# A change to a kernel

A Trainium2 kernel in raw Bass. Each change is traced through the code before it is run; then its result is given, and at the end why.

## The inputs

From the reference program:

~~~python
D_MODEL = 2048
BATCH = 1
SEQ = 256
DEPTH = 1
MEM_LEN = 256
ROPE_THETA = 500000.0
EPS = 1e-6
Q_BLOCK = 128
NEG = -1e30
NSA_HEADS = 16
NSA_KV_HEADS = 4
NSA_HPG = NSA_HEADS // NSA_KV_HEADS
NSA_DK = 96
NSA_DV = 64
NSA_ROT = NSA_DK // 4
CMP_BLOCK = 32
CMP_STRIDE = 16
SEL_BLOCK = 64
SEL_TOPK = 16
WINDOW = 512
MLA_HEADS = 16
MLA_NOPE = 64
MLA_ROPE = 32
MLA_DV = 64
MLA_Q_RANK = 512
MLA_KV_RANK = 256
XA_HEADS = 4
XA_DIM = 128
D_FF = 4 * D_MODEL
SPLITS = (NSA_HEADS * NSA_DK,
          NSA_KV_HEADS * NSA_DK, NSA_KV_HEADS * NSA_DV,
          NSA_KV_HEADS * NSA_DK, NSA_KV_HEADS * NSA_DV,
          NSA_KV_HEADS * NSA_DK, NSA_KV_HEADS * NSA_DV,
          NSA_HEADS * 3,
          MLA_Q_RANK, MLA_KV_RANK, MLA_ROPE,
          D_MODEL, D_MODEL)
D_IN = (NSA_HEADS * NSA_DK + 3 * NSA_KV_HEADS * (NSA_DK + NSA_DV) + NSA_HEADS * 3
        + MLA_Q_RANK + MLA_KV_RANK + MLA_ROPE + 2 * D_MODEL)
PLE_DIM = 256
HEAD_DIM = 128
ATTN_HEADS = 8
def setup_inputs(seed=0):
    out = dict(first_inputs(seed))
    for name, value in second_inputs(seed + 1).items():
        if name != "x":
            out[name + "_2"] = value
    return out
def setup_inputs(seed=0):
    import zlib
    import numpy as np
    out = dict(_drawn_inputs(seed))
    spreads = {}
    factors = {'g_mix': 7.244,
     'cmp_pos_k': 8.0,
     'cmp_pos_v': 8.0,
     'mla_g_q': 8.0,
     'mla_g_kv': 8.0,
     'g_xattn': 8.0,
     'g_mem': 8.0,
     'g_mlp': 2.667,
     'q_norm_2': 8.0,
     'k_norm_2': 8.0,
     'g_ret_2': 3.051,
     'g_ple_2': 22.522,
     'b_ple_gate_2': 200.0}
    for name, (base, spread) in spreads.items():
        noise = np.random.default_rng([zlib.crc32(name.encode()), seed]).standard_normal(out[name].shape)
        drawn = base * np.exp(spread * noise) if base else spread * noise
        out[name] = __import__('jax').numpy.asarray(drawn.astype(out[name].dtype))
    for name, factor in factors.items():
        out[name] = (out[name] * factor).astype(out[name].dtype)
    return out
~~~

## The kernel

This version passes the check below. Parts that the changes do not touch are left out, as marked.

~~~python
from contextlib import ExitStack
import numpy as np
import concourse.bass as bass
from concourse import mybir
F32 = mybir.dt.float32
F32R = mybir.dt.float32r
BF16 = mybir.dt.bfloat16
ALU = mybir.AluOpType
ACT = mybir.ActivationFunctionType
AX = mybir.AxisListType
ds = bass.ds
P = 128
SEQ = 256
TT = SEQ // P
D = 2048
KT = D // P
COLS = 512
GKT = 4
# ... lines 19 to 23 left out
HEADS, KVH, DK, DV = 16, 4, 96, 64
HPG = HEADS // KVH
# ... lines 26 to 34 left out
QR, KVR, ROPE = 512, 256, 32
O_CKV = O_CQ + QR
O_KR = O_CKV + KVR
QKV = O_KR + ROPE
O_GA, O_GB = QKV, QKV + D
ROTA = DK // 4
NOPE = 64
CB, CS = 32, 16
NC = (SEQ - CB) // CS + 1
# ... lines 44 to 50 left out
CAUSAL = 3 * P
CONST = {}
# ... lines 53 to 82 left out
    seen = (np.arange(NC) * CS + CB - 1)[None, None, :] <= (
        np.arange(TT)[None, :, None] * P + np.arange(P)[:, None, None])
# ... lines 85 to 88 left out
    for name, (at, n) in CONST.items():
# ... lines 90 to 94 left out
    for tq, tk in ((0, 0), (1, 0), (1, 1)):
# ... lines 96 to 101 left out
    for name, (at, n) in CONST2.items():
# ... lines 103 to 109 left out
    def loop(self, n, body, first=0):
        for i in range(n):
            body(first + i)
def plan_items():
    items = []
    def add(kind, **what):
# ... lines 116 to 118 left out
        items.append(dict(kind=kind, n=n, p=p, u=u, **what))
        return n
    groups = [("nsa", g) for g in range(KVH)] + [("mla", g) for g in range(HEADS // 4)]
    def preps(i):
        if i >= len(groups):
            return []
        kind, g = groups[i]
        return [("q", kind, g, i % 2), ("k", kind, g, i % 2)]
    for what, kind, g, slot in preps(0):
        last = add("prep", what=what, fam=kind, g=g, slot=slot)
    for i, (kind, g) in enumerate(groups):
        nxt, need = preps(i + 1), last + 1
# ... lines 131 to 137 left out
        for j, (pair, br) in enumerate(todo):
# ... lines 139 to 146 left out
VHEAD = {"nsa": DV, "mla": DV}
BLOCKS = {f: ((0, 0), (1, 0), (1, 1)) for f in ("nsa", "mla")}
BLOCKS2 = BLOCKS["mla"]
KC_AT, KS_AT, KW_AT = 1, 16, 16 + SEQ
def score_cols(it, t):
    if it["fam"] == "nsa" and it["br"] == 1:
        return ((16, 16 + P), (32 + P, 32 + 3 * P))[t]
    bs = [b for b, (tq, _) in enumerate(BLOCKS[it["fam"]]) if tq == t]
    return bs[0] * P, (bs[-1] + 1) * P
def build(nc, a, out):
    items, calls = plan_items()
    total = 469
    ctx = ExitStack()
    with ctx:
        base = -(-nc.sbuf_base // 64) * 64
        KB = 1024
        def sb(name, shape, dtype, at):
            assert at % 4 == 0
            return nc.alloc_sbuf_tensor_at(name, shape, dtype, offset=base + at)
# ... lines 166 to 168 left out
        A_AT, B_AT, H_AT, W_AT = 64 * KB, 96 * KB, 128 * KB, 144 * KB
        ahi = sb("ahi", [P, KT, SEQ], F32R, A_AT)
        alo = sb("alo", [P, KT, SEQ], F32R, A_AT + 16 * KB)
        bhi = sb("bhi", [P, KT, SEQ], F32R, B_AT)
        blo = sb("blo", [P, KT, SEQ], F32R, B_AT + 16 * KB)
        h = sb("h", [P, TT, D], F32, H_AT)
        qkv = sb("qkv", [P, TT, QKV], F32, W_AT)
        P_AT = W_AT + 34464
        prob = sb("prob", [P, 2, 2, CAUSAL], F32, P_AT)
        probT = sb("probT", [P, 2, 2, CAUSAL], F32, P_AT + 6 * KB)
        qm = sb("qm", [P, TT, HEADS * DK], F32, P_AT + 12 * KB)
        C_AT = P_AT + 24 * KB
        chi = sb("chi", [P, 6, SEQ], F32R, H_AT)
# ... lines 182 to 190 stand in the diff
        k1T = sb("k1T", [DK, KVH, SEQ], F32, B_AT + 20 * KB)
        k2T = sb("k2T", [DK, KVH, SEQ], F32, B_AT + 24 * KB)
        w1v = sb("w1v", [DV, CB, DV], F32, P_AT + 12 * KB)
        w2k = sb("w2k", [DK, DK], F32, P_AT)
        w2v = sb("w2v", [DV, DV], F32, P_AT + 512)
# ... lines 196 to 231 left out
        def sc(name, shape, dtype=F32, parts=P):
            n = int(np.prod(shape)) * (2 if dtype == BF16 else 4)
            at = C_AT + small[0]
# ... lines 235 to 246 left out
        gsig = sc("gsig", [TT, HEADS, 3])
        kccT = sc("kccT", [NB4], parts=DK)
        negmax = sc("negmax", [2, 4])
# ... lines 250 to 261 stand in the diff
        junk = sc("junk", [COLS], BF16)
        qss = sc("qss", [2, TT * H2])
        qrs = sc("qrs", [3, TT * H2])
        def const(name):
            at, n = CONST[name]
            return con[:, at:at + n]
        def const2(name):
            at, n = CONST2[name]
            return con2[:, at:at + n]
        ident = const("ident")
        acc = [ctx.enter_context(nc.psum_tensor(f"acc{s}", [P, 2 * COLS], F32)) for s in range(2)]
        tb = [ctx.enter_context(nc.psum_tensor(f"tb{s}", [P, 2 * COLS], F32)) for s in range(2)]
        def sem(name):
            return ctx.enter_context(nc.semaphore(name))
        x_in = [sem(f"x_in{n}") for n in range(4)]
        first_in = [sem(f"first_in{k}") for k in range(GKT - 1)]
        warm, first_turn, first_whi, first_wlo, first_ahi, first_lo = map(sem, ("warm", "first_turn", "first_whi", "first_wlo", "first_ahi", "first_lo"))
        half_done, half_logit, half_sig, half_ready = map(sem, (
            "half_done", "half_logit", "half_sig", "half_ready"))
        const_in, gmix_in, gains_in, cmpw_in, h_in, mem_in = map(sem, (
            "const_in", "gmix_in", "gains_in", "cmpw_in", "h_in", "mem_in"))
        gfin_in, con2_in, ple_in, out_done, setup = map(sem, (
            "gfin_in", "con2_in", "ple_in", "out_done", "setup"))
        raw_in = [sem(f"raw_in{s}") for s in range(RAW)]
        w_hi, w_lo, mm_done = sem("w_hi"), sem("w_lo"), sem("mm_done")
        acc_free = [sem(f"acc_free{s}") for s in range(2)]
        turn_ready, turn_hi, turned = sem("turn_ready"), sem("turn_hi"), sem("turned")
        small_ready = sem("small_ready")
        ssq_done, var_ready, rstd_ready = sem("ssq_done"), sem("var_ready"), sem("rstd_ready")
        h_ready = sem("h_ready")
        hid_ready = sem("hid_ready")
        a_link, v_link = sem("a_link"), sem("v_link")
        cmp_t, cmp_pos, cmp_h, cmp_in, cmp_th, cmp_g, cmp_o, cmp_end = map(sem, (
            "cmp_t", "cmp_pos", "cmp_h", "cmp_in", "cmp_th", "cmp_g", "cmp_o", "cmp_end"))
        mla_ready, gsig_ready = sem("mla_ready"), sem("gsig_ready")
        front, prep_done, exp_done = sem("front"), sem("prep_done"), sem("exp_done")
        cmp_mask, cmp_sub, cmp_exp = sem("cmp_mask"), sem("cmp_sub"), sem("cmp_exp")
        cmp_p, cmp_pt, cmp_pts, cmp_pv, cmp_done = map(sem, (
# ... lines 300 to 305 stand in the diff
        fill_free, gate_b0 = sem("fill_free"), sem("gate_b0")
        mm_half, w_hi_half = sem("mm_half"), sem("w_hi_half")
        xa_front, xa_prep, xa_max, xa_exp, xa_pt, xa_pts, xa_ptv, xa_v, xa_pv, xa_o = map(sem, (
            "xa_front", "xa_prep", "xa_max", "xa_exp", "xa_pt", "xa_pts", "xa_ptv", "xa_v", "xa_pv", "xa_o"))
        mo_turn, mo_heads, mo_front, mo_max, mo_exp, mo_pt, mo_pts, mo_ptv, mo_pv, mo_o = map(sem, (
            "mo_turn", "mo_heads", "mo_front", "mo_max", "mo_exp", "mo_pt", "mo_pts", "mo_ptv", "mo_pv", "mo_o"))
        re_turn, re_heads, re_front, re_dec, re_pv, re_o = map(sem, (
# ... lines 313 to 334 left out
        G_FILL, G_XV, FILL_KT, FILL_COLS = 43, 111, 8, 256
        FILL_UNITS = 2 * KT
        ga0 = qkv[:, :, O_CQ:O_CQ + COLS]
        gb0 = qkv[:, :, O_KC:O_KC + COLS]
# ... lines 339 to 350 stand in the diff
                for _ in range(FILL[m]):
                    seen += 1
                    if seen % FILL_KT == 0:
                        at[m] = seen // FILL_KT
            return at
        FILL_ENDS = fill_ends()
        def fronts(m):
            return sum(it["kind"] != "cmp" for it in items[:m + 1])
        DEPTH = 3
# ... lines 360 to 373 left out
        def v2(ap):
            return ap.rearrange("p (t n) -> p t n", t=2)
        @block.sync
        def _(sp):
# ... lines 378 to 415 left out
            def gates(i):
                at, at_a, at_b = i * COLS - COLS, i * COLS + (O_GA - COLS), i * COLS + (O_GB - COLS)
# ... lines 418 to 470 left out
        def _(pool):
            with nc.allow_non_contiguous_dma(reason="small rows"):
# ... lines 473 to 479 left out
                pool.dma_start(prow[:, 0:DK], a["cmp_pos_k"]).then_inc(gains_in, 16)
                pool.dma_start(prow[:, DK:DK + DV], a["cmp_pos_v"]).then_inc(gains_in, 16)
                pool.wait_ge(mm_done, 12)
                pool.dma_start(w1k[:, :, :], a["cmp_w1_k"].rearrange("(j d) n -> d j n", d=DK)).then_inc(cmpw_in, 16)
                pool.dma_start(w1v[:, :, :], a["cmp_w1_v"].rearrange("(j d) n -> d j n", d=DV)).then_inc(cmpw_in, 16)
                pool.dma_start(w2k[:, :], a["cmp_w2_k"]).then_inc(cmpw_in, 16)
# ... lines 486 to 492 stand in the diff
                               ).then_inc(gfin_in, 16)
                pool.wait_ge(mm_done, 247)
                pool.dma_start(con2[:, :], a["const2"]).then_inc(con2_in, 16)
                for n, g in enumerate(("q_norm_2", "k_norm_2")):
                    pool.dma_start(qkg[:, n, :], a[g].rearrange("(a n) -> a n", a=1).to_broadcast([P, D2])
# ... lines 498 to 503 left out
        def _(pe):
            w = Walk()
            def turn(srcs, wait=None, into=None):
                if wait:
                    wait()
                if w.n["turn"] >= 2:
                    pe.wait_ge(turned, w.val("turn", -1))
                for n, src in enumerate(srcs):
                    last = nc.tensor.transpose((into or tb[w.n["turn"] % 2])[:, n * P:(n + 1) * P], src, ident)
                last.then_inc(turn_ready, 1)
                w.n["turn"] += 1
            def pieces(src, c0, n=GKT):
                return [src[:, t, c0 + k * P:c0 + (k + 1) * P] for k in range(n) for t in range(TT)]
# ... lines 517 to 534 left out
            def chunk(hi, lo, kts=KT, kt0=0, cols=COLS, hook=None, need=(), groups=None, head=None):
                groups = groups or max(1, kts // GKT)
                gk = kts // groups
                fresh()
                hooks = hook if isinstance(hook, dict) else {groups // 2: hook} if hook else {}
                for j in range(groups):
                    if j in hooks:
                        hooks[j]()
                    if j in need:
                        pe.wait_ge(turned, w.val("turn", -need[j] if isinstance(need, dict) else 0))
                    pe.wait_ge(w_hi, w.val("group", 1))
                    products(w.n["chunk"], 0, cols, *(head if head and j == 0 else (hi, lo)),
                             [kt0 + j * gk + k for k in range(gk)], w.n["group"] % SPLIT, 0, cols, j == 0, j == groups - 1,
                             between=lambda: pe.wait_ge(w_lo, w.val("group", 1))).then_inc(mm_done, 1)
                    w.n["group"] += 1
                w.n["chunk"] += 1
            AHEAD = {0: 2, 1: 1, 2: 1, 3: 0}
# ... lines 552 to 666 left out
            def value_of(it, hd, t):
                f, g = it["fam"], it["g"]
                if f == "nsa":
                    o = (O_VS if it["br"] == 1 else O_VW) + g * DV
                    return qkv[:, t, o:o + DV]
                return vm[:, t, hd * DV:(hd + 1) * DV]
            filled = [0]
            def fill(n):
                for u in range(filled[0], filled[0] + n):
                    if u == KT:
                        pe.wait_ge(fill_free, 1)
                    unit(u, G_FILL, tb[1][:, COLS:2 * COLS], ahi, alo)
                filled[0] += n
            def unit(u, g0, into, act_hi, act_lo):
# ... lines 681 to 685 left out
                for t in range(TT):
                    o = into[:, t * FILL_COLS:(t + 1) * FILL_COLS]
                    hi, lo = (x[:, kt, t * P:(t + 1) * P] for x in (act_hi, act_lo))
                    nc.tensor.matmul(o, hi, whi[:, g % SPLIT, wc], start=kt == 0 and t == 0, stop=False,
                                     skip_group_check=True)
                    nc.tensor.matmul(o, hi, wlo[:, g % SPLIT, wc], start=False, stop=False, skip_group_check=True)
                    last = nc.tensor.matmul(o, lo, whi[:, g % SPLIT, wc], start=False, stop=kt == KT - 1,
                                            skip_group_check=True)
# ... lines 694 to 696 left out
            def attend(ready):
                ms = list(calls[0])
# ... lines 699 to 701 left out
                def front_of(m):
# ... lines 703 to 718 left out
                    else:
                        pe.wait_ge(prep_done, it["need"])
# ... lines 721 to 723 left out
                        for n in range(2):
# ... lines 725 to 729 left out
                            for t in range(TT):
                                at, end = score_cols(it, t)
                                nk = end - at
                                if it["br"] == 1:
                                    at, nk = at - NC, nk + NC
# ... lines 735 to 739 left out
                    last.then_inc(front, 1)
                def middle_of(m):
# ... lines 742 to 748 stand in the diff
                        if items[m - 1]["kind"] == "cmp":
                            pe.wait_ge(cmp_pts, items[m - 1]["n"] + 1)
                        for n in range(2):
                            for b in range(len(BLOCKS[it["fam"]])):
# ... lines 753 to 755 left out
                    elif it["kind"] == "cmp":
                        pe.wait_ge(cmp_p, it["n"] + 1)
                        pe.wait_ge(pts_done, it["p"])
                        pe.wait_ge(ptv_done, it["p"])
                        for t in range(TT):
                            last = nc.tensor.transpose(tb[0][:, t * COLS + CAUSAL:(t + 1) * COLS],
                                                       pc[:, t, :, :].rearrange("p h c -> p (h c)"), ident)
                        last.then_inc(cmp_pt, 1)
                def end_of(m):
# ... lines 765 to 793 stand in the diff
                    if m <= ms[-1]:
                        front_of(m)
                    if ms[0] <= m - deep:
                        end_of(m - deep)
                    if ms[0] <= m - deep + 1 <= ms[-1]:
                        middle_of(m - deep + 1)
# ... lines 800 to 807 stand in the diff
                    if c is not None:
                        taken_by(pe, c)
                    if extra:
                        pe.wait_ge(*extra)
                turn(pieces(src, n * COLS), wait)
            def gates(i, last=False):
                mixed_turn = lambda n: (lambda: turn_chunk(mixed, n, C_MIX + 4 * n + 1)) if last else None
                chunk(ahi, alo)
# ... lines 816 to 828 stand in the diff
            chunk(mhi, mlo, hook=lambda: (turn_chunk(memt, 0, extra=(mem_in, 16)), turn_chunk(memt, 1)))
            chunk(mhi, mlo, hook=lambda: (turn_chunk(memt, 2), turn_chunk(memt, 3)))
            chunk(mhi, mlo, hook=lambda: (turn_chunk(h, 0, C_OUT), turn_chunk(h, 1, C_OUT + 1)))
            chunk(bhi, blo, hook=lambda: (turn_chunk(h, 2, C_OUT + 2), turn_chunk(h, 3, C_OUT + 3)), need=(0,))
            def x_heads(src, into):
# ... lines 834 to 837 left out
            def x_scores(pair, into):
                for n in range(2):
                    hd = 2 * pair + n
# ... lines 841 to 852 left out
            def x_values(pair, into):
# ... lines 854 to 856 left out
                for n in range(2):
                    hd = 2 * pair + n
# ... lines 859 to 874 left out
            def x_turn_out(pair):
                turn(pieces(ox, 2 * pair * P, 2), lambda: pe.wait_ge(xa_o, pair + 1),
                     into=tb[1][:, pair * COLS:(pair + 1) * COLS])
# ... lines 878 to 1075 left out
        def _(act):
# ... lines 1077 to 1088 left out
            def block_of(n, hook=None, ev=None, early=False):
                def out():
                    act.wait_ge(mm_done, w.val("used", n))
                    ev()
                hooks = hook if isinstance(hook, dict) else {n // 2: hook} if hook else {}
                for j in range(n + 1):
                    if j in hooks:
                        hooks[j]()
                    if early and j == n - 1:
                        out()
                    if j < n:
                        conv(1)
                if ev and not early:
                    out()
                w.n["used"] += n
                w.n["chunk"] += 1
# ... lines 1105 to 1114 left out
            def turn(hi, kt0, n=GKT, g=None, src=None):
                act.wait_ge(turn_ready, w.val("turn", 1))
                src = src or tb[w.n["turn"] % 2]
                if g is None:
                    last = nc.scalar.activation(hi[:, kt0:kt0 + n, :].rearrange("p k n -> p (k n)"),
                                                src[:, 0:n * SEQ], ACT.Copy)
                else:
                    for k in range(n):
                        last = nc.scalar.activation(hi[:, kt0 + k, :], src[:, k * SEQ:(k + 1) * SEQ], ACT.Copy,
                                                    scale=g[:, k:k + 1])
                last.then_inc(turn_hi, 1)
                w.n["turn"] += 1
# ... lines 1127 to 1192 left out
            block_of(4, {1: lambda: (turn(chi, 0, 4, gT2[:, 0:4]), latent_squares(O_CQ, QR, R_CQ, 7)),
                         2: lambda: (turn(chi, 4, 2, gT2[:, 4:6]), latent_squares(O_CKV, KVR, R_CKV, 8)),
                         3: lambda: (root(R_CQ), root(R_CKV))},
                     ev=lambda: take(lambda t: ga0[:, t, :], ACT.Sigmoid, R_X))
# ... lines 1197 to 1210 left out
            def fill_out(half):
                act.wait_ge(mm_done, G_FILL + 2 * half + 2)
# ... lines 1213 to 1216 left out
                last.then_inc(fill_free, 1)
            def conv_half(half):
# ... lines 1219 to 1222 left out
                nc.scalar.activation(whi[:, g % SPLIT, part], raw[:, g % RAW, part], ACT.Copy
                                     ).then_inc(w_hi if half else w_hi_half, 1)
                w.n["group"] += half
            def fill_step(m):
                if m - 1 in FILL_ENDS:
                    if FILL_ENDS[m - 1] == 2:
                        fill_out(0)
# ... lines 1230 to 1239 stand in the diff
                        nc.scalar.activation(probT[:, p % 2, 0, :], tb[0][:, 0:len(BLOCKS[f]) * P],
                                             ACT.Copy).then_inc(pts_done, 1)
                    if m not in calls[0]:
# ... lines 1243 to 1246 left out
                    if it["kind"] == "prep":
# ... lines 1248 to 1258 left out
                        nc.scalar.activation((qT if it["what"] == "q" else kT)[0:d, it["slot"], k0:k0 + n],
                                             s[0:d, 0:n], ACT.Copy, scale=scale).then_inc(prep_done, 1)
                    elif it["kind"] == "cmp":
                        act.wait_ge(cmp_sub, it["n"] + 1)
                        nc.scalar.activation(pc_s[:, :, :, :], pc_s[:, :, :, :], ACT.Exp).then_inc(cmp_exp, 1)
                    elif it["kind"] == "attn":
                        act.wait_ge(max_done, it["n"] + 1)
                        p = it["p"]
                        for n in range(2):
                            for t in range(TT):
                                bs = [b for b, (tq, _) in enumerate(BLOCKS[f]) if tq == t]
                                at, end = bs[0] * P, (bs[-1] + 1) * P
                                c0, c1 = score_cols(it, t)
                                last = nc.scalar.activation(
                                    prob[:, p % 2, n, at:end], s[:, n * COLS + c0:n * COLS + c1], ACT.Exp,
# ... lines 1274 to 1279 stand in the diff
                mixed_turn = lambda n: (lambda: turn(mhi, 4 * n)) if last else None
# ... lines 1281 to 1295 stand in the diff
                turn(bhi, 4 * n, g=gain("g_mem")[:, 4 * n:4 * n + 4])
                squares(memt, R_MEM, n)
# ... lines 1298 to 1302 left out
            block_of(4, lambda: (xa_turn(2), xa_turn(3), root(R_XA)),
                     ev=lambda: take(lambda t: kvx[:, t, col(0)], r=R_MEM))
            def x_heads(n, dst, src, scale):
                act.wait_ge(xa_front, n)
                nc.scalar.activation(dst[:, 0, :], src[:, :], ACT.Copy, scale=scale).then_inc(xa_prep, 1)
# ... lines 1308 to 1316 left out
            def x_probs(pair, s):
                act.wait_ge(xa_pt, pair + 1)
                nc.scalar.activation(probTx[:, pair, 0, :], s[:, 0:COLS], ACT.Copy).then_inc(xa_pts, 1)
# ... lines 1320 to 1327 left out
            block_of(4, {3: lambda: x_heads(1, kTx, tb[0], 1.0)},
                     ev=lambda: take(lambda t: qx[:, t, :], r=R_XA), early=True)
# ... lines 1330 to 1451 left out
        def _(dve):
            w = Walk()
            V = nc.vector
            def link(ins):
                ins.then_inc(v_link, 1)
                w.n["link"] += 1
            def linked():
                dve.wait_ge(v_link, w.val("link"))
# ... lines 1460 to 1469 left out
            def block_of(n, hook=None, ev=None, early=False):
                def out():
                    dve.wait_ge(mm_done, w.val("used", n))
                    c = w.n["chunk"]
                    ev(acc[c % 2], acc_free[c % 2])
                hooks = hook if isinstance(hook, dict) else {n // 2: hook} if hook else {}
                for j in range(n + 1):
                    if j in hooks:
                        hooks[j]()
                    if early and j == n - 1:
                        out()
                    if j < n:
                        conv(1)
                if ev and not early:
                    out()
                w.n["used"] += n
                w.n["chunk"] += 1
            def turn(hi, lo, kt0, n=GKT, g=None, src=None):
                dve.wait_ge(turn_hi, w.val("turn", 1))
                src = src or tb[w.n["turn"] % 2]
                if g is None:
                    flat = lambda x: x[:, kt0:kt0 + n, :].rearrange("p k n -> p (k n)")
                    last = V.tensor_tensor(flat(lo), src[:, 0:n * SEQ], flat(hi).bitcast(F32), ALU.subtract)
                else:
                    for k in range(n):
                        last = V.scalar_tensor_tensor(lo[:, kt0 + k, :], src[:, k * SEQ:(k + 1) * SEQ],
                                                      g[:, k:k + 1], hi[:, kt0 + k, :].bitcast(F32),
                                                      ALU.mult, ALU.subtract)
                last.then_inc(turned, 1)
                w.n["turn"] += 1
# ... lines 1500 to 1568 left out
            half = ROTA // 2
# ... lines 1570 to 1631 left out
            def query_latent_rope(t):
# ... lines 1633 to 1635 left out
                c_, s_ = (cs[n][:, t:t + 1, :].to_broadcast([P, HEADS, bh]) for n in ("cosb", "sinb"))
                rope(qr[:, t, :, NOPE:NOPE + bh], qr[:, t, :, NOPE + bh:DK], c_, s_, scratch(rtmp2, HEADS, bh),
                     by=(mla_ready, t + 1))
            second_half(lambda t: kcat[:, t, 8:16, 0:NOPE], R_CKV, lambda s: s.rearrange("p (h d) -> p h d", d=NOPE))
# ... lines 1640 to 1649 stand in the diff
                if it["kind"] == "attn":
                    p, f = it["p"], it["fam"]
                    dve.wait_ge(front, fronts(m))
                    b4 = const("cadd").rearrange("p (t c) -> p t c", t=TT).unsqueeze(1).to_broadcast([P, 2, TT, NC])
# ... lines 1654 to 1666 left out
                elif it["kind"] == "cmp":
# ... lines 1668 to 1671 left out
                    linked()
                    V.tensor_tensor(fl(pc_s[:, :, :, :]), fl(pc_s[:, :, :, :]), wide(csum[:, 0, :]), ALU.subtract
                                    ).then_inc(cmp_sub, 1)
            def probs_of(m):
# ... lines 1676 to 1682 stand in the diff
                if it["kind"] == "attn":
                    dve.wait_ge(pt_done, it["n"] + 1)
                    V.tensor_copy(probT[:, p % 2, 1, :], tb[0][:, COLS:COLS + len(BLOCKS[f]) * P]).then_inc(ptv_done, 1)
# ... lines 1686 to 1741 stand in the diff
                    dve.wait_ge(w_hi, w.val("group", 1))
                else:
                    dve.wait_ge(w_hi_half, n)
                ins = V.tensor_tensor(wlo[:, g % SPLIT, part], raw[:, g % RAW, part],
# ... lines 1746 to 1748 left out
                w.n["group"] += half
            def attend():
                ms = calls[0]
                deep = DEPTH
# ... lines 1753 to 1759 stand in the diff
                        probs_of(m)
                    if m - 1 in FILL_ENDS:
# ... lines 1762 to 1767 stand in the diff
                block_of(4)
                mixed_turn = lambda n: (lambda: turn(mhi, mlo, 4 * n)) if last else None
                block_of(2, mixed_turn(0), ev=lambda s, done: (
                    dve.wait_ge(acc_free[(w.n["chunk"] - 1) % 2], w.val("chunk", -1, 2) + 1),
                    V.tensor_tensor(out_(), v2(s[:, :]), sga[:, :, :], ALU.mult).then_inc(done, 1)))
                block_of(4, mixed_turn(1))
                def second(s, done):
                    c = w.n["chunk"]
                    dve.wait_ge(acc_free[(c - 1) % 2], w.val("chunk", -1, 2) + 1)
                    dve.wait_ge(acc_free[c % 2], w.val("chunk", -2, 2) + 1)
                    link(V.tensor_tensor(sgb[:, :, :], v2(s[:, :]), sgb[:, :, :], ALU.mult))
# ... lines 1779 to 1788 stand in the diff
            def first_second(s, done):
                taken_by(dve, C_MIX)
                dve.wait_ge(gate_b0, 1)
# ... lines 1792 to 1799 stand in the diff
                turn(hi, lo, 4 * n, g=gain(g)[:, 4 * n:4 * n + 4])
            dve.wait_ge(h_in, 16)
            mem_turn = lambda n: gturn(bhi, blo, "g_mem", n)
# ... lines 1803 to 2013 left out
            def gud(pairs=4, first=False, last=False):
                for n in range(pairs):
                    def gate(s, done):
                        dve.wait_ge(gate_sig, w.val("gate", 1))
                        for t in range(TT):
                            ins = V.scalar_tensor_tensor(gsl[:, t, :], s[:, t * COLS:(t + 1) * COLS],
# ... lines 2020 to 2022 left out
                    def up(s, done):
                        dve.wait_ge(acc_free[(w.n["chunk"] - 1) % 2], w.val("chunk", -1, 2) + 1)
                        for t in range(TT):
                            ins = V.scalar_tensor_tensor(hid1[n % 2][:, t, :], s[:, t * COLS:(t + 1) * COLS],
# ... lines 2027 to 2106 left out
~~~

## The check

Each version is built for the chip and then run in the instruction-level simulator with its race detector on. The run must end, and the outputs must be finite and agree with the reference within bounds. A version can fail by a data race, a semaphore race, a deadlock, NaN or inf, wrong values, a read of memory that it has not written, or a refusal by the build. The simulator fills memory that was never written with NaN and refuses most reads of bytes that still belong to an earlier tile.

## Change 1, to the kernel above

~~~diff
--- before.py
+++ after.py
@@ -182,9 +182,9 @@
         clo = sb("clo", [P, 6, SEQ], F32R, H_AT + 6 * KB)
         qT = sb("qT", [P, 2, 4 * SEQ], F32, H_AT)
         kT = sb("kT", [P, 2, 4 * SEQ], F32, H_AT + 8 * KB)
-        kcat = sb("kcat", [P, TT, HEADS, DK], F32, B_AT)
-        vm = sb("vm", [P, TT, HEADS * DV], F32, B_AT + 12 * KB)
-        bdv = sb("bdv", [P, KVH, HPG * DV], F32, B_AT + 28 * KB)
+        kcat = sb("kcat", [P, TT, HEADS, DK], F32, B_AT + 16 * KB)
+        vm = sb("vm", [P, TT, HEADS * DV], F32, B_AT + 8 * KB)
+        bdv = sb("bdv", [P, KVH, HPG * DV], F32, B_AT)
         w1k = sb("w1k", [DK, CB, DK], F32, B_AT)
         v1T = sb("v1T", [DV, KVH, SEQ], F32, B_AT + 12 * KB)
         v2T = sb("v2T", [DV, KVH, SEQ], F32, B_AT + 16 * KB)
@@ -250,12 +250,11 @@
         sums = sc("sums", [4, 4])
         rinv = sc("rinv", [2, 4])
         csum = sc("csum", [4, 8])
-        o_tmp = nc.alloc_sbuf_tensor_at("o_tmp", [P, 2, TT, DV], F32, offset=base + B_AT + 20 * KB)
         rtmp = nc.alloc_sbuf_tensor_at("rtmp", [P, 4, TT * HEADS * ROPE // 2], F32, offset=base + P_AT + 4 * KB)
-        rtmp2 = nc.alloc_sbuf_tensor_at("rtmp2", [P, 4, HEADS * ROPE // 2], F32, offset=base + B_AT + 24 * KB)
-        pc_s = nc.alloc_sbuf_tensor_at("pc_s", [P, TT, HPG, NC], F32, offset=base + B_AT + 21 * KB)
-        pc = nc.alloc_sbuf_tensor_at("pc", [P, TT, HPG, 32], F32, offset=base + B_AT + 22 * KB)
-        pcT = nc.alloc_sbuf_tensor_at("pcT", [P, TT, P], F32, offset=base + B_AT + 23 * KB)
+        rtmp2 = nc.alloc_sbuf_tensor_at("rtmp2", [P, 4, HEADS * ROPE // 2], F32, offset=base + B_AT + 28 * KB)
+        pc_s = nc.alloc_sbuf_tensor_at("pc_s", [P, TT, HPG, NC], F32, offset=base + B_AT + 4 * KB)
+        pc = nc.alloc_sbuf_tensor_at("pc", [P, TT, HPG, 32], F32, offset=base + B_AT + 5 * KB)
+        pcT = nc.alloc_sbuf_tensor_at("pcT", [P, TT, P], F32, offset=base + B_AT + 6 * KB)
         grows = nc.alloc_sbuf_tensor_at("grows", [P, P], F32, offset=base + P_AT + 4 * KB)
         grows2 = nc.alloc_sbuf_tensor_at("grows2", [32, P], F32, offset=base + P_AT + 4608)
         prow = nc.alloc_sbuf_tensor_at("prow", [CB, DK + DV], F32, offset=base + P_AT + 5 * KB)
@@ -300,6 +299,7 @@
             "cmp_p", "cmp_pt", "cmp_pts", "cmp_pv", "cmp_done"))
         max_done, pt_done, pv_done, o_done = map(sem, ("max_done", "pt_done", "pv_done", "o_done"))
         pts_done, ptv_done = sem("pts_done"), sem("ptv_done")
+        scaled, o_hi, o_lo = sem("scaled"), sem("o_hi"), sem("o_lo")
         qk_var, qk_rstd, qk_ready, r_var, r_rstd, r_ready = map(sem, (
             "qk_var", "qk_rstd", "qk_ready", "r_var", "r_rstd", "r_ready"))
         gate_sig, out_ready, z_rstd = sem("gate_sig"), sem("out_ready"), sem("z_rstd")
@@ -339,12 +339,20 @@
         def fill_plan():
             plan = {m: 1 for m in calls[0] if m < 2 or items[m]["kind"] != "prep"}
             last = calls[0][-1]
-            for m in (last - 15, last - 16, last - 10, last - 6, last - 4, last - 2):
+            for m in (last - 15, last - 16, last - 10, last - 6):
                 del plan[m]
             plan.update({2: 2, 4: 2, last + 1: 1, last + 2: 1})
-            assert sum(plan.values()) == FILL_UNITS - 2
+            assert sum(plan.values()) == FILL_UNITS
             return plan
         FILL = fill_plan()
+        def group_of(it):
+            return it["g"] + (0 if it["fam"] == "nsa" else KVH)
+        def group_start(m):
+            it = items[m]
+            return it["kind"] == "attn" and it["pair"] == 0 and it["br"] in (0, 1)
+        def group_end(m):
+            it = items[m]
+            return it["kind"] == "attn" and it["pair"] == 1 and it["br"] in (0, 2)
         def fill_ends():
             at, seen = {}, 0
             for m in sorted(FILL):
@@ -486,7 +494,7 @@
                 pool.dma_start(w2v[:, :], a["cmp_w2_v"]).then_inc(cmpw_in, 16)
                 pool.wait_ge(pv_done, items[calls[0][-1]]["u"] + 1)
                 pool.dma_start(h[:, :, :], tok(a["x"])).then_inc(h_in, 16)
-                pool.wait_ge(turned, 14)
+                pool.wait_ge(turned, 10)
                 pool.dma_start(memt[:, :, :], tok(a["mem"])).then_inc(mem_in, 16)
                 pool.wait_ge(xa_pv, 2)
                 pool.dma_start(gfin[:, :], a["g_final"].rearrange("(a n) -> a n", a=1).to_broadcast([P, D])
@@ -742,7 +750,7 @@
                     it = items[m]
                     if it["kind"] == "attn":
                         p = it["p"]
-                        pe.wait_ge(exp_done, it["n"] + 1)
+                        pe.wait_ge(scaled, it["n"] + 1)
                         if it["n"] >= 1:
                             pe.wait_ge(pts_done, it["n"])
                             pe.wait_ge(ptv_done, p)
@@ -765,29 +773,29 @@
                     it = items[m]
                     if it["kind"] == "prep":
                         return
-                    u = it["u"]
-                    if u:
-                        pe.wait_ge(o_done, u)
+                    pairs_at = lambda n: tb[1][:, n * SEQ:(n + 1) * SEQ]
                     if it["kind"] == "cmp":
                         pe.wait_ge(cmp_pts, it["n"] + 1)
-                        for t in range(TT):
-                            last = nc.tensor.matmul(tb[1][:, t * HPG * DV:(t + 1) * HPG * DV],
-                                                    pcT[:, t, :], bdv[:, it["g"], :], start=True, stop=True)
+                        for pair in range(2):
+                            last = nc.tensor.matmul(pairs_at(pair), bdv[:, it["g"], pair * P:(pair + 1) * P],
+                                                    pcT[:, :, :].rearrange("p t i -> p (t i)"),
+                                                    start=False, stop=False, skip_group_check=True)
                         last.then_inc(pv_done, 1)
                     else:
                         f, p = it["fam"], it["p"]
-                        dv = VHEAD[f]
+                        first = group_start(m)
+                        if first and group_of(it):
+                            pe.wait_ge(o_done, group_of(it))
                         pe.wait_ge(ptv_done, p + 1)
                         pe.wait_ge(pts_done, it["n"] + 1)
-                        for n in range(2):
-                            hd = 4 * it["g"] + 2 * it["pair"] + n
-                            for t in range(TT):
-                                bs = [b for b, (tq, _) in enumerate(BLOCKS[f]) if tq == t]
-                                o = tb[1][:, (n * TT + t) * dv:(n * TT + t + 1) * dv]
-                                for b in bs:
-                                    last = nc.tensor.matmul(o, probT[:, p % 2, n, b * P:(b + 1) * P],
-                                                            value_of(it, hd, BLOCKS[f][b][1]),
-                                                            start=b == bs[0], stop=b == bs[-1])
+                        o = pairs_at(it["pair"])
+                        for tk in range(TT):
+                            for n in range(2):
+                                hd = 4 * it["g"] + 2 * it["pair"] + n
+                                last = nc.tensor.matmul(o[n * DV:(n + 1) * DV, tk * P:SEQ], value_of(it, hd, tk),
+                                                        probT[:, p % 2, n, 2 * tk * P:(2 + tk) * P],
+                                                        start=first and tk == 0, stop=it["br"] != 1 and tk == 1,
+                                                        skip_group_check=True)
                         last.then_inc(pv_done, 1)
                 deep = DEPTH
                 for m in range(ms[0], ms[-1] + 1 + deep):
@@ -800,8 +808,6 @@
                     fill(FILL.get(m, 0))
                 for m in ms[-2:]:
                     pe.wait_ge(*released(m))
-            def attended():
-                pe.wait_ge(o_done, items[-1]["u"] + 1)
             attend({("nsa", "q"): (cmp_in, 2), ("mla", "q"): (mla_ready, 2)})
             def turn_chunk(src, n, c=None, extra=None):
                 def wait():
@@ -816,13 +822,10 @@
                 chunk(bhi, blo, 8, hook=mixed_turn(0))
                 chunk(ahi, alo, hook=mixed_turn(1))
                 chunk(bhi, blo, 8, kt0=8, hook=mixed_turn(2))
-            turn(pieces(qkv, 0))
-            fill(2)
-            turn(pieces(qkv, 4 * P), into=acc[0])
-            chunk(bhi, blo, 8, need={0: 1, 1: 1},
-                  hook={1: lambda: (attended(), turn(pieces(qm, 0)))})
-            chunk(bhi, blo, 8, kt0=8, need={0: 1, 1: 0},
-                  hook={0: lambda: turn(pieces(qm, 4 * P), lambda: pe.wait_ge(fill_free, 2))})
+            for half in range(2):
+                chunk(bhi, blo, 8, kt0=8 * half,
+                      hook={j: lambda n=2 * half + j: pe.wait_ge(o_lo, n + 1) for j in range(2)})
+            pe.wait_ge(fill_free, 2)
             w.loop(2, gates)
             gates(3, last=True)
             chunk(mhi, mlo, hook=lambda: turn_chunk(mixed, 3, C_MIX + 13), need=AHEAD)
@@ -1230,10 +1233,27 @@
                     conv_half(0)
                 if m - 2 in FILL_ENDS:
                     conv_half(1)
+            def o_out(m):
+                it = items[m]
+                n = group_of(it)
+                act.wait_ge(pv_done, it["u"] + 1)
+                for t in range(TT):
+                    src = tb[1][:, 0:COLS].rearrange("p (k t i) -> p k t i", k=2, t=TT)[:, :, t, :]
+                    dst = (qkv if it["fam"] == "nsa" else qm)[:, t, 2 * it["g"] * P:2 * (it["g"] + 1) * P]
+                    last = nc.scalar.activation(dst.rearrange("p (k i) -> p k i", i=P), src, ACT.Copy)
+                last.then_inc(o_done, 1)
+            def o_rounded(n):
+                for t in range(TT):
+                    src = (qkv if n < 2 else qm)[:, t, n % 2 * COLS:(n % 2 + 1) * COLS]
+                    last = nc.scalar.activation(bhi[:, 4 * n:4 * n + 4, t * P:(t + 1) * P],
+                                                src.rearrange("p (k i) -> p k i", i=P), ACT.Copy)
+                last.then_inc(o_hi, 1)
             def attend():
                 back = DEPTH - 1
                 for m in range(calls[0][0], calls[0][-1] + 1 + back):
                     fill_step(m)
+                    if m - DEPTH in calls[0] and group_end(m - DEPTH):
+                        o_out(m - DEPTH)
                     if m - back in calls[0] and items[m - back]["kind"] == "attn":
                         f, p = items[m - back]["fam"], items[m - back]["p"]
                         act.wait_ge(pt_done, items[m - back]["n"] + 1)
@@ -1274,6 +1294,8 @@
                                     bias=negmax[:, p % 2, n * TT + t:n * TT + t + 1],
                                     accum_out=sums[:, p % 4, n * TT + t:n * TT + t + 1])
                         last.then_inc(exp_done, 1)
+                    if m in (calls[0][-1] - 1, calls[0][-1]):
+                        o_rounded(m - calls[0][-1] + 1)
             attend()
             def gates(i, last=False):
                 block_of(4, None, lambda: take(lambda t: sga[:, t, :], ACT.Sigmoid, R_X))
@@ -1281,15 +1303,16 @@
                 block_of(2, mixed_turn(0))
                 block_of(4, mixed_turn(1), lambda: take(lambda t: sgb[:, t, :], ACT.Sigmoid, R_X))
                 block_of(2, mixed_turn(2))
-            turn(bhi, 0)
+            o_out(calls[0][-1])
             conv(1)
             w.n["used"] += 4
+            o_rounded(2)
+            o_rounded(3)
             fill_out(1)
-            turn(bhi, 4, src=acc[0])
             def second_gate():
                 nc.scalar.activation(gb0, gb0, ACT.Sigmoid).then_inc(gate_b0, 1)
-            block_of(2, {1: lambda: turn(bhi, 8)})
-            block_of(2, {0: lambda: turn(bhi, 12), 1: second_gate})
+            block_of(2)
+            block_of(2, {1: second_gate})
             w.loop(2, gates)
             gates(3, last=True)
             def mem_turn(n):
@@ -1640,10 +1663,6 @@
             query_latent_rope(0)
             second_half(lambda t: vm[:, t, col(1)], R_CKV)
             query_latent_rope(1)
-            def o_view(it):
-                hd = 4 * it["g"] + 2 * it["pair"]
-                src = qkv if it["fam"] == "nsa" else qm
-                return src[:, :, 0:HEADS * DV].rearrange("p t (h d) -> p h t d", d=DV)[:, hd:hd + 2]
             def front_of(m):
                 it = items[m]
                 s = acc[bank(m)]
@@ -1676,7 +1695,45 @@
                 it = items[m]
                 b4 = const("cmul").rearrange("p (t c) -> p t c", t=TT).unsqueeze(2).to_broadcast([P, TT, HPG, NC])
                 dve.wait_ge(cmp_exp, it["n"] + 1)
-                V.tensor_tensor(pc[:, :, :, 0:NC], pc_s[:, :, :, :], b4, ALU.mult).then_inc(cmp_p, 1)
+                flat = pc[:, :, :, 0:NC].rearrange("p t h c -> p (t h) c")
+                link(V.tensor_tensor(pc[:, :, :, 0:NC], pc_s[:, :, :, :], b4, ALU.mult))
+                linked()
+                link(V.tensor_reduce(csum[:, 1, :], flat, AX.X, ALU.add))
+                linked()
+                link(V.tensor_scalar(csum[:, 1, :], csum[:, 1, :], 1e-30, None, ALU.max))
+                linked()
+                link(V.reciprocal(csum[:, 2, :], csum[:, 1, :]))
+                linked()
+                link(V.tensor_tensor(csum[:, 3, :].rearrange("p (t h) -> p t h", t=TT),
+                                     csum[:, 2, :].rearrange("p (t h) -> p t h", t=TT),
+                                     gsig[:, :, HPG * it["g"]:HPG * (it["g"] + 1), 0], ALU.mult))
+                linked()
+                V.tensor_tensor(flat, flat, csum[:, 3, :].unsqueeze(2).to_broadcast([P, TT * HPG, NC]), ALU.mult
+                                ).then_inc(cmp_p, 1)
+            def scale_of(m):
+                it = items[m]
+                if it["kind"] != "attn":
+                    return
+                p = it["p"]
+                dve.wait_ge(exp_done, it["n"] + 1)
+                if it["n"]:
+                    dve.wait_ge(scaled, it["n"])
+                linked()
+                link(V.reciprocal(rinv[:, 0, :], sums[:, p % 4, :]))
+                linked()
+                r = rinv[:, 0, :].rearrange("p (n t) -> p n t", t=TT)
+                if it["fam"] == "nsa":
+                    if it["n"] == 0:
+                        dve.wait_ge(gsig_ready, 1)
+                    hd = 4 * it["g"] + 2 * it["pair"]
+                    link(V.tensor_tensor(rinv[:, 1, :].rearrange("p (n t) -> p n t", t=TT), r,
+                                         gsig[:, :, hd:hd + 2, it["br"]].rearrange("p t h -> p h t"), ALU.mult))
+                    linked()
+                    r = rinv[:, 1, :].rearrange("p (n t) -> p n t", t=TT)
+                for t in range(TT):
+                    x = prob[:, p % 2, :, t * P:(2 * t + 1) * P]
+                    last = V.tensor_tensor(x, x, r[:, :, t:t + 1].to_broadcast([P, 2, (t + 1) * P]), ALU.mult)
+                last.then_inc(scaled, 1)
             def middle_of(m):
                 it = items[m]
                 f, p, u = it.get("fam"), it["p"], it["u"]
@@ -1686,56 +1743,14 @@
                 elif it["kind"] == "cmp":
                     dve.wait_ge(cmp_pt, it["n"] + 1)
                     V.tensor_copy(pcT[:, :, :], v2(tb[0][:, :])[:, :, CAUSAL:COLS]).then_inc(cmp_pts, 1)
-            def end_of(m):
-                it = items[m]
-                if it["kind"] == "cmp":
-                    dve.wait_ge(cmp_p, it["n"] + 1)
-                    link(V.tensor_reduce(csum[:, 1, :], pc[:, :, :, 0:NC].rearrange("p t h c -> p (t h) c"),
-                                         AX.X, ALU.add))
-                    linked()
-                    link(V.tensor_scalar(csum[:, 1, :], csum[:, 1, :], 1e-30, None, ALU.max))
-                    linked()
-                    link(V.reciprocal(csum[:, 2, :], csum[:, 1, :]))
-                    linked()
-                    if it["n"] == 0:
-                        dve.wait_ge(gsig_ready, 1)
-                    link(V.tensor_tensor(csum[:, 3, :].rearrange("p (t h) -> p t h", t=TT),
-                                         csum[:, 2, :].rearrange("p (t h) -> p t h", t=TT),
-                                         gsig[:, :, HPG * it["g"]:HPG * (it["g"] + 1), 0], ALU.mult))
-                    dve.wait_ge(pv_done, it["u"] + 1)
-                    dve.wait_ge(o_done, it["u"])
-                    linked()
-                    g = it["g"]
-                    o = qkv[:, :, g * HPG * DV:(g + 1) * HPG * DV]
-                    src = tb[1][:, 0:TT * HPG * DV]
-                    each = src.rearrange("p (h d) -> p h d", d=DV)
-                    link(V.tensor_tensor(each, each, csum[:, 3, :].unsqueeze(2).to_broadcast([P, TT * HPG, DV]), ALU.mult))
-                    linked()
-                    V.tensor_tensor(o, o, v2(src), ALU.add).then_inc(o_done, 1)
-                elif it["kind"] == "attn":
-                    f, u = it["fam"], it["u"]
-                    dv = VHEAD[f]
-                    dve.wait_ge(pv_done, u + 1)
-                    src = tb[1][:, 0:4 * dv].rearrange("p (n t d) -> p n t d", n=2, t=TT)
-                    linked()
-                    if u:
-                        dve.wait_ge(o_done, u)
-                    link(V.reciprocal(rinv[:, 0, :], sums[:, it["p"] % 4, :]))
-                    linked()
-                    r = rinv[:, 0, :].rearrange("p (n t) -> p n t", t=TT)
-                    if f == "nsa":
-                        hd = 4 * it["g"] + 2 * it["pair"]
-                        link(V.tensor_tensor(rinv[:, 1, :].rearrange("p (n t) -> p n t", t=TT), r,
-                                             gsig[:, :, hd:hd + 2, it["br"]].rearrange("p t h -> p h t"), ALU.mult))
-                        linked()
-                        r = rinv[:, 1, :].rearrange("p (n t) -> p n t", t=TT)
-                    k = r.unsqueeze(3).to_broadcast([P, 2, TT, dv])
-                    if f == "nsa" and it["br"] == 2:
-                        link(V.tensor_tensor(o_tmp[:, :, :, :], src, k, ALU.mult))
-                        linked()
-                        V.tensor_tensor(o_view(it), o_view(it), o_tmp[:, :, :, :], ALU.add).then_inc(o_done, 1)
-                    else:
-                        V.tensor_tensor(o_view(it), src, k, ALU.mult).then_inc(o_done, 1)
+            def o_rest(n):
+                dve.wait_ge(o_hi, n + 1)
+                for t in range(TT):
+                    src = (qkv if n < 2 else qm)[:, t, n % 2 * COLS:(n % 2 + 1) * COLS]
+                    at = (slice(None), slice(4 * n, 4 * n + 4), slice(t * P, (t + 1) * P))
+                    last = V.tensor_tensor(blo[at], src.rearrange("p (k i) -> p k i", i=P), bhi[at].bitcast(F32),
+                                           ALU.subtract)
+                last.then_inc(o_lo, 1)
             def conv_half(half, n):
                 g, part = w.n["group"], slice(half * GSIZE // 2, (half + 1) * GSIZE // 2)
                 if half:
@@ -1753,7 +1768,7 @@
                 for m in range(ms[0], ms[-1] + 1 + deep):
                     if m <= ms[-1]:
                         front_of(m)
-                    for step, k in ((end_of, m - deep), (middle_of, m - deep + 1)):
+                    for step, k in ((scale_of, m - 1), (middle_of, m - deep + 1)):
                         if k in ms:
                             step(k)
                     if m in ms and items[m]["kind"] == "cmp":
@@ -1762,6 +1777,8 @@
                         conv_half(0, FILL_ENDS[m - 1])
                     if m - 2 in FILL_ENDS:
                         conv_half(1, FILL_ENDS[m - 2])
+                    if m in (ms[-1], ms[-1] + 1):
+                        o_rest(m - ms[-1])
             attend()
             def gates(i, last=False):
                 out_ = lambda: mixed[:, :, col(i) if isinstance(i, int) else ds(i * COLS, COLS)]
@@ -1779,10 +1796,10 @@
                     linked()
                     V.tensor_tensor(out_(), out_(), sgb[:, :, :], ALU.add).then_inc(done, 1)
                 block_of(2, mixed_turn(2), ev=second)
-            turn(bhi, blo, 0)
             conv(1)
             w.n["used"] += 4
-            turn(bhi, blo, 4, src=acc[0])
+            o_rest(2)
+            o_rest(3)
             def first_mixed(s, done):
                 taken_by(dve, C_GA0)
                 V.tensor_tensor(mixed[:, :, col(0)], v2(s[:, :]), ga0, ALU.mult).then_inc(done, 1)
@@ -1792,8 +1809,8 @@
                 link(V.tensor_tensor(gb0, v2(s[:, :]), gb0, ALU.mult))
                 linked()
                 V.tensor_tensor(mixed[:, :, col(0)], mixed[:, :, col(0)], gb0, ALU.add).then_inc(done, 1)
-            block_of(2, {1: lambda: turn(bhi, blo, 8)}, ev=first_mixed)
-            block_of(2, {0: lambda: turn(bhi, blo, 12)}, ev=first_second)
+            block_of(2, ev=first_mixed)
+            block_of(2, ev=first_second)
             w.loop(2, lambda i: gates(i + 1))
             gates(3, last=True)
             def gturn(hi, lo, g, n):
~~~

### Trace

1. Hunks in order.
- The SBUF map moves kcat, vm, bdv, rtmp2, pc_s, pc and pcT inside the B region, and o_tmp goes.
- Semaphores scaled, o_hi and o_lo are new.
- FILL deletes four entries instead of six and must total 32. group_of, group_start and group_end are new.
- Pool waits turned 10 instead of 14 before the memt load.
- PE middle waits scaled. PE end_of accumulates transposed outputs in bank 0 of tb[1], and o_done counts groups.
- The PE tail drops attended, fill(2) and four turns, then waits o_lo and fill_free.
- ACT gains o_out and o_rounded, and its tail is rewritten.
- DVE drops o_view. Its probs_of normalises, scale_of scales prob, and end_of goes.
- DVE gains o_rest, calls scale_of(m - 1), and has a new tail.

2. Map, in bytes from B_AT. bdv is 4*256*4 = 4096 at 0..4K. pc_s is 480 bytes at 4K, pc 1024 at 5K, pcT 1024 at 6K. vm is 8K at 8..16K, kcat 12K at 16..28K, rtmp2 4K at 28..32K. These are disjoint. bdv and part of vm now share bytes with w1k (0..12K), and kcat shares with v2T, k1T and k2T. The first writes of bdv, the zeroing of pc's pad columns and the last reads of w1k are in left-out lines, so nothing is concluded there.

3. PV shapes. For tk=0 the stationary is value [128,64] and the moving operand is probT columns 0:256, blocks (0,0) and (1,0). The output is 256 columns, for t=0 and t=1. For tk=1 the moving operand is columns 256:384, block (1,1), with output columns 128:256. Head n starts at partition 64n, in separate quadrants. The products match.

4. Do the start flags lose sums? Pair 0 starts with n=0 clearing quadrants 0-1 of the bank and n=1 clearing quadrants 2-3. Pair 1 has first False and finds clear bits at columns 256:512, so it overwrites and then adds. The Trainium skill (PSUM page) gives exactly this for two groups on disjoint columns. The cmp product writes both pairs with start=False. In the old code br 1 overwrote while cmp and br 2 added, so cmp follows br 1. Its sum lands on set bits.

5. Reuse of bank 0. At a group's start PE executes `pe.wait_ge(o_done, group_of(it))`: 0 is skipped, then 1 through 7. ACT increments o_done once per group after its two reads. For group_end at last, ACT's loop stops at last+2, and `o_out(calls[0][-1])` after attend supplies the eighth. Fill uses columns 512:1024, the other bank. That wait closes the overwrite question.

6. Scaling. `dve.wait_ge(exp_done, it["n"] + 1)` precedes the reads of sums and prob, and `dve.wait_ge(scaled, it["n"])` protects rinv from the previous multiply. Slices t*128:(2t+1)*128 are 0:128 and 128:384, widths 128 and 256, matching the broadcasts. PE waits scaled before transposing. In probs_of every dependent step has link and linked. gsig_ready is awaited by the scale of the first attention item, which precedes the first cmp item.

7. Fill plan. The plan summed to 30 with six deletions, so four deletions give 32 and the assert holds. What does fill_ends now return? `if seen % FILL_KT == 0: at[m] = seen // FILL_KT`, with FILL_KT 8. Previously 30 units gave ends 1, 2 and 3 only, and unit 32 came from fill(2) outside the plan. Now the largest key is last+2 with one unit, so seen reaches 32 there and FILL_ENDS[last+2] = 4.

8. Who reacts to that new entry?
- PE's loop runs to last+3, so it issues the unit at last+2.
- ACT has `back = DEPTH - 1` = 2 and `range(calls[0][0], calls[0][-1] + 1 + back)`, so its last m is last+2. fill_step tests `m - 1 in FILL_ENDS`, at most last+1. The entry is never seen, and conv_half(0) runs for ends 1, 2 and 3 only, leaving w_hi_half at 3.
- DVE has `deep = DEPTH` = 3 and `range(ms[0], ms[-1] + 1 + deep)`, so its last m is last+3. There m - 1 = last+2 is in FILL_ENDS, and `conv_half(0, FILL_ENDS[m - 1])` is called with n = 4.

9. Does that call block? In DVE's conv_half the half 0 branch is `dve.wait_ge(w_hi_half, n)`, here ≥ 4. The increment is in ACT's conv_half, `.then_inc(w_hi if half else w_hi_half, 1)`. After attend ACT runs o_out, conv(1), o_rounded and fill_out. conv(1) is the full conversion, whose partners wait on w_hi. No printed line after the loop raises w_hi_half. The value stays 3 and DVE stops at m = last+3.

10. Consequence. DVE never reaches `o_rest(2)`, so o_lo stays at 2. PE's second half-chunk hook waits o_lo ≥ 3, which does not come; PE already stops in the first half-chunk, whose second group waits w_lo ≥ 49. In the old version the entry did not exist, so the different loop lengths of ACT and DVE were harmless.

11. ACT tail. `o_out(calls[0][-1])` writes qm columns 768:1024; conv(1) and o_rounded(2) follow, then o_rounded(3) reads qm columns 512:1024. ACT has no wait on o_done 8, and PE has none either. The skill's VectorE page reports same-engine reads after writes as stale without a semaphore, a ScalarE accumulator case included, although an intervening op removed the DVE case. Here several activations intervene. This is a possible race, which the detector could report before the stall is declared.

12. Early rounding. o_rounded(0) writes bdv's bytes and o_rounded(1) those of pc_s, pc and pcT, with only MLA items left; the NSA PV products preceded o_done 4. blo 0..8K lies on kcat, whose last prep transposes precede the fronts that DVE awaited. The last groups' vm bytes are written by o_rounded(2) and (3) after the final pv_done. These orders hold.

13. Weighing. The unmatched w_hi_half wait follows from counts on every schedule. The ACT read after write in step 11 is a rival whose report depends on how strict the detector is. The forecast is a hang, with DVE waiting for a fourth w_hi_half.

Verdict before the run: it deadlocks (chance of passing: 5 in 100).

### Result

The version failed with a data race.

~~~text
RaceCondition: Single-core race (core 0)
READ(qm_60) without proper synchronization with prior op WRITE(qm_60) which is Activation instruction #293, but this READ is only synchronized with Activation instructions through #292.
Prior Instruction I-16134 : ACT Activation wait:S[pv_done]>=28 out=[dt.float32@qm_60_set+768:[[3072, 128], [1, 256]]] in=[dt.float32@tb1_set:[[1024, 128], [256, 2], [1, 128]], 0, 1, 0] func=ActivationFunctionType.Copy 
Current Instruction I-16141 : ACT Activation out=[dt.float32r@bhi_54_set+3072:[[4096, 128], [256, 4], [1, 128]]] in=[dt.float32@qm_60_set+512:[[3072, 128], [1, 512]], 0, 1, 0] func=ActivationFunctionType.Copy 
~~~

## Trying a fix

Step 11 found this: WRITE #293 to qm_60+768 is `o_out(calls[0][-1])`, and the unsynchronised READ from +512 is `o_rounded(3)`, synchronised only through #292. Rounding needs `o_done`. Steps 8 and 9 found the hang still ahead, DVE's fourth `w_hi_half`, so end 4 leaves FILL_ENDS.

~~~diff
--- before.py
+++ after.py
@@ -359,5 +359,5 @@
                 for _ in range(FILL[m]):
                     seen += 1
-                    if seen % FILL_KT == 0:
+                    if seen % FILL_KT == 0 and seen < FILL_UNITS:
                         at[m] = seen // FILL_KT
             return at
@@ -1244,4 +1244,5 @@
                 last.then_inc(o_done, 1)
             def o_rounded(n):
+                act.wait_ge(o_done, 2 * n + 2)
                 for t in range(TT):
                     src = (qkv if n < 2 else qm)[:, t, n % 2 * COLS:(n % 2 + 1) * COLS]
~~~

Each rounding reads two groups' columns, so it waits for 2, 4, 6 or 8 increments of `o_done`; all are issued earlier on ACT, and PE's group waits chain them. FILL_ENDS again holds ends 1 to 3, while FILL still issues 32 units and conv(1) serves the next group. Left-out users of FILL_ENDS and a later race or wrong value behind the new tail remain the risks. A pass is more likely than not. Chance of passing: 80 in 100.

The patched version passed the check.

The run confirms that the pair is ordered and that the check finds no fault behind it; the patched version was not run on a chip. The patch cures the race: eight increments of `o_done` cover the last write. PE's group waits stop at 7, so they do not chain the eighth increment, as the try said they did; only the new wait covers it. The waits for n = 0 to 2 repeat order that already stood. No run tested either hunk alone, so the predicted hang is not proven.

## Why change 1 failed

The rule comes from the message: the checker does not accept ACT program order as completion of an earlier ACT write. Groups 0 to 6 are covered through PE's `o_done` waits and ACT's later `pv_done` waits; group 7 has no successor. Before the change `attended()` waited for the last `o_done` before PE read `qm`.

Chip harm from this pair is unclear: the Trainium skill's VectorE page measured stale same-engine reads, and one intervening op cured the DVE case.

The trace in hindsight. Step 11 found the exact pair, but softened it with "Here several activations intervene", and step 13 ranked it below the hang. A DVE observation about staleness was used to discount an ordering check on ACT. The missing wait on `o_done` 8 holds on every schedule.

The ranking also ignored when each fault is met. DVE may stand at `dve.wait_ge(w_hi_half, n)` while ACT goes on. PE needs DVE's `scaled` and `ptv_done` of the last item, issued before DVE's m = last+3, so the last `pv_done` still arrives and ACT reaches the read.

The count in steps 7 to 9 holds on recounting, but no run showed that hang. The patched version drops the entry, so its pass does not test it.

To carry over. When a change makes one engine both write and later read a buffer, check that each read, the last group's above all, follows a wait or an explicit drain that covers the write's completion. Before ranking a hang first, check whether the other engines still reach an unordered access while one is stalled.
